# A change to a kernel

A Trainium2 kernel in raw Bass. Each change is traced through the code before it is run; then its result is given, and at the end why.

## The inputs

From the reference program:

~~~python
D_MODEL = 1024
BATCH = 1
SEQ = 128
DEPTH = 2
DEC_BATCH = 1
DEC_SEQ = 512
PAST_LEN = 128
GRID_W = 64
MIX_W = D_MODEL
N_HEADS = 4
QK_DIM = 64
V_DIM = 2 * QK_DIM
ATTN_W = N_HEADS * V_DIM
F_GROUPS = 4
F_CH = (MIX_W - ATTN_W) // F_GROUPS
FOURIER_W = F_GROUPS * F_CH
QK_W = N_HEADS * 2 * QK_DIM
IN_W = 2 * QK_W + ATTN_W + FOURIER_W
ROPE_THETA = 10000.0
Q_BLOCK = 128
D_FF = 2816
N_EXPERTS = 8
TOP_K = 2
D_FF_E = 1024
N_DENSE = (DEPTH + 1) // 2
N_MOE = DEPTH // 2
N_MOD = 6
EPS = 1e-6
kernel_name = "hybrid_diffattn_fnet_prefix_dit_step"
_drawn_inputs = setup_inputs
def setup_inputs(seed: int = 0) -> dict:
    key = jax.random.key(seed)
    ks = jax.random.split(key, 24)
    D = D_MODEL
    def nrm(k, shape, s):
        return jax.random.normal(k, shape, jnp.float32) * s
    return {
        "x_prompt": nrm(ks[0], (BATCH, SEQ, D), 1.0),
        "x_sample": nrm(ks[1], (DEC_BATCH, DEC_SEQ, D), 1.0),
        "cache_k": nrm(ks[2], (DEC_BATCH, DEPTH, PAST_LEN, N_HEADS, 2, QK_DIM), 1.0),
        "cache_v": nrm(ks[3], (DEC_BATCH, DEPTH, PAST_LEN, N_HEADS, V_DIM), 1.0),
        "c": nrm(ks[4], (DEC_BATCH, D), 1.0),
        "c_ctx": nrm(ks[5], (D,), 1.0),
        "g_attn_pre": 1.0 + nrm(ks[6], (DEPTH, D), 0.05),
        "g_attn_post": 1.0 + nrm(ks[7], (DEPTH, D), 0.05),
        "g_ffn_pre": 1.0 + nrm(ks[8], (DEPTH, D), 0.05),
        "g_ffn_post": 1.0 + nrm(ks[9], (DEPTH, D), 0.05),
        "w_ada": nrm(ks[10], (DEPTH, D, N_MOD * D), 0.5 * D ** -0.5),
        "b_ada": nrm(ks[11], (DEPTH, N_MOD * D), 0.01),
        "w_in": nrm(ks[12], (DEPTH, D, IN_W), D ** -0.5),
        "lam_params": nrm(ks[13], (DEPTH, 4, QK_DIM), 0.1),
        "g_subln": 1.0 + nrm(ks[14], (DEPTH, V_DIM), 0.05),
        "w_fnet": nrm(ks[15], (DEPTH, F_GROUPS, F_CH, F_CH), F_CH ** -0.5),
        "w_out": nrm(ks[16], (DEPTH, MIX_W, D), MIX_W ** -0.5),
        "w_gate": nrm(ks[17], (N_DENSE, D, D_FF), D ** -0.5),
        "w_up": nrm(ks[18], (N_DENSE, D, D_FF), D ** -0.5),
        "w_down": nrm(ks[19], (N_DENSE, D_FF, D), D_FF ** -0.5),
        "w_router": nrm(ks[20], (N_MOE, D, N_EXPERTS), D ** -0.5),
        "e_gate": nrm(ks[21], (N_MOE, N_EXPERTS, D, D_FF_E), D ** -0.5),
        "e_up": nrm(ks[22], (N_MOE, N_EXPERTS, D, D_FF_E), D ** -0.5),
        "e_down": nrm(ks[23], (N_MOE, N_EXPERTS, D_FF_E, D), D_FF_E ** -0.5),
    }
def setup_inputs(seed=0):
    import zlib
    import numpy as np
    out = dict(_drawn_inputs(seed))
    spreads = {}
    factors = {}
    for name, (base, spread) in spreads.items():
        noise = np.random.default_rng([zlib.crc32(name.encode()), seed]).standard_normal(out[name].shape)
        drawn = base * np.exp(spread * noise) if base else spread * noise
        out[name] = __import__('jax').numpy.asarray(drawn.astype(out[name].dtype))
    for name, factor in factors.items():
        out[name] = (out[name] * factor).astype(out[name].dtype)
    return out
~~~

## The kernel

This version passes the check below. Parts that the changes do not touch are left out, as marked.

~~~python
import math
from contextlib import ExitStack
import numpy as np
import concourse.bass as bass
from concourse import mybir
from concourse.alu_op_type import AluOpType as ALU
F32 = mybir.dt.float32
F32R = mybir.dt.float32r
U32 = mybir.dt.uint32
I32 = mybir.dt.int32
ACT = mybir.ActivationFunctionType
AX = mybir.AxisListType
D = 1024
KC = D // 128
L = 2
T_LAT, T_CTX, PAST = 512, 128, 128
T = T_LAT + T_CTX
NT = T // 128
# ... lines 19 to 23 left out
FIRST = 8
# ... lines 25 to 40 left out
def plan_units():
    units = [("ada", 0, u) for u in range(FIRST)]
# ... lines 43 to 57 left out
def stat_no(l, kind, t=0):
    if kind == "pre_a" and l == 0:
        return t + 1
    if kind == "sub":
        return l * 21 + 6
    base = {"post_a": 6 + 21 * l, "pre_f": 6 + 21 * l, "post_f": 16 + 21 * l, "pre_a": 16}[kind]
    if kind == "post_f" and l == L - 1:
        return base + t + 1
    if kind[:4] == "post":
        return base + max(2 * t - 1, 0) + 1
    return base + min(2 * t + 2, 2 * NT - 1) + 1
def stat_col(l, kind, t=0):
    return l * 40 + {"pre_a": 0, "sub": 20, "post_a": 5, "pre_f": 10, "post_f": 15}[kind] + t
# ... lines 71 to 85 left out
        before, k = self.total[b], self.per.get(b, 0) if self.i is not None else 0
# ... lines 87 to 89 left out
def build(nc, dram, out):
# ... lines 91 to 93 left out
    with ExitStack() as ctx:
        def sem(name):
            return ctx.enter_context(nc.semaphore(name))
# ... lines 97 to 171 left out
        rstd = sb("rstd", [128, L * 40])
# ... lines 173 to 213 left out
        x_wait = nc.dram_tensor("x_wait", (128, NT, D), F32, kind="Internal").ap()
# ... lines 215 to 220 left out
        raw_landed = [sem(f"raw_landed{s}") for s in range(RING)]
        wh_ready, wl_ready = sem("wh_ready"), sem("wl_ready")
        wl_first = sem("wl_first")
        sums_used = sem("sums_used")
        bank_full = [sem(f"bank_full{b}") for b in range(8)]
        bank_free = [sem(f"bank_free{b}") for b in range(8)]
        params_landed, x_landed = sem("params_landed"), sem("x_landed")
        cache_landed, stored = sem("cache_landed"), sem("stored")
        pool_const, pool_step = sem("pool_const"), sem("pool_step")
        cond_act, cond_ready = sem("cond_act"), sem("cond_ready")
        act_const = sem("act_const")
        dft_ready = sem("dft_ready")
        arow_ready, mod_ready, mul_ready = sem("arow_ready"), sem("mod_ready"), sem("mul_ready")
        ssq_ready, rstd_ready = sem("ssq_ready"), sem("rstd_ready")
        z_ready = sem("z_ready")
        nrm_v_ready, nrm_h_ready, hn_ready = sem("nrm_v_ready"), sem("nrm_h_ready"), sem("hn_ready")
        q_out, k_out, f_out, v_out = sem("q_out"), sem("k_out"), sem("f_out"), sem("v_out")
        rope_ready = sem("rope_ready")
        nmax_ready, exp_ready, a_ready, aT_ready = sem("nmax_ready"), sem("exp_ready"), sem("a_ready"), sem("aT_ready")
        o_ready = sem("o_ready")
        sub_v_ready, sub_h_ready, mxa_ready = sem("sub_v_ready"), sem("sub_h_ready"), sem("mxa_ready")
        m12_ready = sem("m12_ready")
        zh_ready, zl_ready = sem("zh_ready"), sem("zl_ready")
        mf_h_ready, mf_ready = sem("mf_h_ready"), sem("mf_ready")
        y_ready, x_ready = sem("y_ready"), sem("x_ready")
        gcol_ready, gate_ready = sem("gcol_ready"), sem("gate_ready")
        lam_v, lam_e = sem("lam_v"), sem("lam_e")
        sg_ready, hv_ready, hid_h_ready, hid_ready = sem("sg_ready"), sem("hv_ready"), sem("hid_h_ready"), sem("hid_ready")
# ... lines 249 to 255 stand in the diff
        yh_ready, yl_ready = sem("yh_ready"), sem("yl_ready")
        dve_step = sem("dve_step")
        act_step = sem("act_step")
        slot_ready = sem("slot_ready")
        fills = Fills()
        block = ctx.enter_context(nc.Block())
        vector_low = (0, 2, 4)
        def low_made(eng, n):
            if n in vector_low:
                eng.wait_ge(wl_first, n // 2 + 1)
            else:
                eng.wait_ge(wl_ready, n + 1)
        @block.tensor
        def _(pe):
            mm = nc.tensor.matmul
            def fill(key, b):
                before = fills.next(key, b)
                if not (isinstance(before, int) and before == 0):
                    pe.wait_ge(bank_free[b], before)
            def all_read():
                for b in range(8):
                    if fills.total[b]:
                        pe.wait_ge(bank_free[b], fills.total[b])
# ... lines 279 to 308 left out
            def turn_norm(l, kind, product):
                all_read()
                m = 2 * l + (kind == "pre_f")
                pe.wait_ge(z_ready, NT * (m + 1))
# ... lines 313 to 512 left out
            def hidden(l, key, n0, i, slots, k):
                for part, name in enumerate(("gate", "up")):
                    if key[0] == "first" and part == 0:
# ... lines 516 to 537 left out
            def dense():
# ... lines 539 to 541 left out
                hidden(l, ("first", l), n0, 0, [n0 % RING, (n0 + 1) % RING], 0)
# ... lines 543 to 558 left out
            def experts():
# ... lines 560 to 576 left out
                pe.wait_ge(sel_ready, 1)
# ... lines 578 to 654 left out
                pe.wait_ge(trips_ready, 1)
# ... lines 656 to 674 left out
            for u in range(FIRST):
# ... lines 676 to 678 left out
            ada_turn(FIRST - 1, 5)
            for l in range(L):
                turn_norm(l, "pre_a", first_products(unit_no["in", l, 0], [("in", l, 0), ("in", l, 1)]))
# ... lines 682 to 685 left out
                first = first_products(unit_no["gate", 0, 0], [(("first", 0), "gate", j) for j in range(2)])
                turn_norm(l, "pre_f", first if l == 0 else router_products)
                (dense, experts)[l]()
        def full(eng, key, i=0, back=0):
            b, first, k = fills.named[key]
            first -= back * k
            eng.wait_ge(bank_full[b], first + i * k if k else first)
        def multiplied(eng, n):
# ... lines 694 to 707 left out
            else:
                full(eng, (("body", l) if u else ("first", l), kind, 1), u - 1)
# ... lines 710 to 712 left out
        def _(sp):
            sp.dma_start(consts[:, :], dram["consts"]).then_inc(params_landed, 16)
            sp.dma_start(vcol[:, :, :], dram["vcol"]).then_inc(params_landed, 16)
            sp.dma_start(lamt[:, :, :], dram["lam"]).then_inc(params_landed, 16)
            sp.dma_start(w_rt[:, :, :], dram["w_router"]).then_inc(params_landed, 16)
            sp.dma_start(w_fn[:, :], dram["w_fnet"][0]).then_inc(params_landed, 16)
            def unit(n, i=0, k=0, slot=None):
                s = n % RING
                if k:
                    sp.wait_ge(wl_ready, n - RING + 1 + i * k)
                elif n >= RING:
                    low_made(sp, n - RING)
                src = dram["stream"][n] if not k else dram["stream"][bass.ds(n + i * k, 1)].rearrange("a p n -> p (a n)")
                sp.dma_start(raw[s][:, :], src).then_inc(raw_landed[s], 16)
            def expert(e, turn):
                for j in range(N_EU):
                    m = N_STATIC + j
                    sp.wait_ge(wl_ready, m - RING + 1 + turn * N_EU)
                    sp.dma_start(raw[m % RING][:, :], dram["stream"][bass.ds(m + e * N_EU, 1)].rearrange("a p n -> p (a n)")).then_inc(raw_landed[m % RING], 16)
# ... lines 732 to 735 left out
            sp.dma_start(x[:, :, :], dram["x"]).then_inc(x_landed, 16)
            for l in range(L):
                first = unit_no["in", l, 0]
                while n < first + RING + 1:
                    unit(n)
                    n += 1
                multiplied(sp, first)
                sp.dma_start(kT[:, :, T_LAT:T], dram["cache_k"][l]).then_inc(cache_landed, 16)
                sp.dma_start(vt[:, NT, :], dram["cache_v"][l]).then_inc(cache_landed, 16)
# ... lines 745 to 748 left out
                sp.wait_ge(k_out, H * (l + 1))
                sp.wait_ge(v_out, 2 * NT * (l + 1))
                sp.dma_start(out["new_k"][l], kT[:, :, T:T + T_CTX]).then_inc(stored, 16)
                sp.dma_start(out["new_v"][l], vt[:, 4, :]).then_inc(stored, 16)
                if l == 1:
                    sp.wait_ge(x_ready, 2 * NT)
                    sp.dma_start(w_fn[:, :], dram["w_fnet"][1]).then_inc(params_landed, 16)
                if l == 1:
                    break
                body = unit_no["gate", l, 0] + 2 + RING
                while n < body:
                    unit(n)
                    n += 1
                last = unit_no["down", l, N_BLK - 1]
                trips = (last - n) // RING
                with sp.Fori(0, trips) as i:
                    for j in range(RING):
                        unit(n + j, i, RING)
                n += trips * RING
                while n <= last:
                    unit(n)
                    n += 1
            while n < N_STATIC:
                unit(n)
                n += 1
            with sp.Fori(0, E) as e:
                expert(e, e)
            sp.wait_ge(trips_ready, 1)
            rounds = sp.value_load(trips_i[0:1, 1:2], min_val=1, max_val=ROUNDS)
            with sp.If(rounds > 1):
# ... lines 779 to 784 stand in the diff
            sp.wait_ge(stored, 16 * (2 * L + NT))
        @block.gpsimd
        def _(pool):
            nc.gpsimd.memset(ones[:, :], 1.0).then_inc(pool_const, 1)
            nc.gpsimd.memset(mhalf[:, :], -0.5).then_inc(pool_const, 1)
            pool.wait_ge(pool_const, 2)
            steps = [0]
            def split(n, i=0, k=0, count=1):
                s = n % RING
                pool.wait_ge(wh_ready, n + 1 + i * k)
                nc.gpsimd.tensor_tensor(wl[s][:, :], raw[s][:, :], wh[s][:, :].bitcast(F32), ALU.subtract).then_inc(wl_ready, count)
            def rsqrt(l, kind, width, no, count=1):
                c = stat_col(l, kind, no)
                pool.wait_ge(ssq_ready, stat_no(l, kind, no))
                nc.gpsimd.tensor_scalar(msq[:, c:c + count], ssq[:, c:c + count], 1.0 / width, EPS, ALU.mult, ALU.add).then_inc(pool_step, 1)
                steps[0] += 1
                pool.wait_ge(pool_step, steps[0])
                nc.gpsimd.tensor_tensor(rstd[:, c:c + count], msq[:, c:c + count], mhalf[:, 0:count], ALU.pow).then_inc(rstd_ready, 1)
            def two_norms(first, second):
                for t in range(NT + 1):
                    if t < NT:
                        rsqrt(*first, D, t)
                    if t:
                        rsqrt(*second, D, t - 1)
# ... lines 809 to 814 left out
            for l in range(L):
                if l == 0:
                    for n in range(1, FIRST):
                        if n not in vector_low:
                            split(n, count=1 + (n - 1 in vector_low))
                        if n == FIRST - 2:
                            for t in range(NT):
                                rsqrt(0, "pre_a", D, t)
                    n = FIRST
# ... lines 824 to 826 left out
                two_norms((l, "post_a"), (l, "pre_f"))
# ... lines 828 to 839 left out
                else:
                    for j in range(RING):
                        split(n + j)
                    full(pool, ("ht", 1, NT - 1))
                    nc.gpsimd.memset(eacc[:, :, :], 0.0).then_inc(acc_zero, 1)
                    pool.wait_ge(trips_ready, 1)
                    last = pool.value_load(trips_i[0:1, 2:3], min_val=E - 1, max_val=ROUNDS * E - 1)
                    with pool.Fori(0, last) as i:
                        for j in range(RING, N_EU + RING):
                            split(n + j, i, N_EU)
                    for j in range(RING, N_EU):
                        split(n + j, last, N_EU)
                if l + 1 < L:
                    two_norms((l, "post_f"), (l + 1, "pre_a"))
                else:
                    for t in range(NT):
                        rsqrt(l, "post_f", D, t)
        @block.scalar
        def _(act):
            chain = [0]
            def split(n, i=0, k=0):
                s = n % RING
                act.wait_ge(raw_landed[s], 16 * (n // RING + 1) + i * (16 * (k // RING)))
                if not k and n >= RING:
                    multiplied(act, n - RING)
                nc.scalar.copy(wh[s][:, :], raw[s][:, :]).then_inc(wh_ready, 1)
# ... lines 866 to 880 stand in the diff
                act.wait_ge(mul_ready, m + 1)
                for c in range(KC):
                    b = fills.named["turn", m, c][0]
                    full(act, ("turn", m, c))
                    if c >= 2:
                        act.wait_ge(hn_ready, KC * m + c - 1)
                    for cond, (lo, hi) in enumerate(((0, T_LAT), (T_LAT, T))):
                        nc.scalar.activation(nrm_v[:, c % 2, lo:hi], ps[:, b * BANK + lo:b * BANK + hi], ACT.Identity,
                                             bias=modc[:, l, sh * KC + c, cond:cond + 1], scale=mulc[:, m, c, cond:cond + 1]).then_inc(nrm_v_ready, 1)
                    act.wait_ge(nrm_v_ready, 2 * (KC * m + c + 1))
                    nc.scalar.copy(hn_h[:, c, :], nrm_v[:, c % 2, :]).then_inc(nrm_h_ready, 1)
                    act.nop().then_inc(bank_free[b], 1)
            n = 0
            def ahead(stage):
                nonlocal n
                while n < min(stage + RING, N_STATIC):
                    split(n)
                    n += 1
            act.wait_ge(params_landed, 80)
            cs = cond_s[:, :, :]
            vc = vcol[:, 0, V_C:V_C + 16].rearrange("p (a c) -> p c a", a=2)
            nc.scalar.activation(cs, vc, ACT.Silu).then_inc(cond_act, 1)
            act.wait_ge(cond_act, 1)
            nc.scalar.copy(cond_p[:, :, 0:2], cs).then_inc(cond_act, 1)
            nc.scalar.copy(dft_h[:, :], consts[:, 256:512]).then_inc(act_const, 1)
            nc.scalar.copy(rt_h[:, :, :], w_rt[:, :, :]).then_inc(act_const, 1)
            full(act, ("lam",))
            free(nc.scalar.activation(lame[:, :, :].rearrange("p l a -> p (l a)"), bank(0, 0, 2 * L), ACT.Exp), ("lam",))
            for u in range(FIRST):
                ahead(u)
                if u == 5:
# ... lines 912 to 917 stand in the diff
                for u in range(6):
                    ahead(n_in + u)
                    for j in range(2):
                        c = 2 * u + j
                        if c < 4:
                            full(act, ("in", l, c))
                            nc.scalar.copy(qT[:, c, :].rearrange("p (a n) -> p a n", a=2), pair(2 * (c % 4))).then_inc(q_out, 1)
                            act.wait_ge(q_out, H * l + c + 1)
                            act.nop().then_inc(bank_free[2 * (c % 4)], 1)
                        if c >= 8:
                            full(act, ("in", l, c))
                            nc.scalar.copy(fT[:, c - 8, :].rearrange("p (a n) -> p a n", a=2), pair(2 * (c % 4))).then_inc(f_out, 1)
                            act.wait_ge(f_out, G * l + c - 8 + 1)
                            act.nop().then_inc(bank_free[2 * (c % 4)], 1)
                for u in range(6, 8):
                    ahead(n_in + u)
                nu = n_in + 8
                def turned(s):
                    full(act, ("aT", l, s))
                    w = T if s % NT < 4 else 128
                    nc.scalar.copy(aT[:, s % 2, 0:w], bank(4, 0, w)).then_inc(aT_ready, 1)
                    act.wait_ge(aT_ready, 20 * l + s + 1)
                    act.nop().then_inc(bank_free[4], 1)
                for s in range(H * NT):
# ... lines 942 to 945 left out
                    for m in range(2):
# ... lines 947 to 950 left out
                        nc.scalar.activation(dst, src, ACT.Exp, bias=nmx[:, m:m + 1], scale=SCALE,
# ... lines 952 to 974 left out
                two_norms((l, "post_a"), (l, "pre_f"), junk2)
                norm_high(l, "pre_f")
# ... lines 977 to 979 left out
                def silu(key, i, first):
# ... lines 981 to 989 left out
                silu(("first", l), 0, True)
# ... lines 991 to 1013 left out
                two_norms((l, "post_f"), (l + 1, "pre_a"), junk)
            act.wait_ge(x_ready, 3 * NT)
            act.dma_start(x_wait, x[:, :, :]).then_inc(x_saved, 16)
# ... lines 1017 to 1041 left out
            act.wait_ge(x_saved, 16)
            act.wait_ge(trips_ready, 1)
            last = act.value_load(trips_i[0:1, 2:3], min_val=E - 1, max_val=ROUNDS * E - 1)
            sums = 3 * L
            def turn(i, more):
# ... lines 1047 to 1052 left out
                    act.nop().then_inc(bank_free[2 * (q % 2)], 1)
                    exp_split((3, 5, 8, 11)[q], i)
                    if q < EXP_BLK - 1 or more:
                        full(act, ("exp", "up", q), i)
                        exp_split((4, 6, 9, N_EU)[q], i)
                    if q:
                        act.wait_ge(sums_used, sums + q + i * (EXP_BLK - 1))
                    if 0 < q < EXP_BLK - 1:
                        exp_split((None, 7, 10)[q], i)
                    act.wait_ge(ehv_ready, q + 1 + i * EXP_BLK)
                    nc.scalar.copy(ehid_h[:, :, :], esg[:, :, :]).then_inc(ehid_h_ready, 1)
                if more:
                    exp_split(N_EU + 1, i)
                picked("next", range(0, KC // 2), i)
                act.wait_ge(gslot_ready, 1 + i)
                for st in range(2):
                    for hf in range(2):
                        full(act, ("y", st, hf), i)
                        nc.scalar.activation(y_h[:, st, hf * 512:(hf + 1) * 512], bank(4 + 2 * st + hf, 0, 512), ACT.Copy,
                                             scale=gslot[:, st:st + 1]).then_inc(yh_ready, 1)
                if more:
                    exp_split(N_EU + 2, i)
                picked("next", range(KC // 2, KC), i)
            with act.Fori(0, last) as i:
# ... lines 1077 to 1083 stand in the diff
        @block.vector
        def _(dve):
            v = nc.vector
            chain = [0]
            def link(ins):
                chain[0] += 1
                ins.then_inc(dve_step, 1)
                dve.wait_ge(dve_step, chain[0])
            def ada_row(l, u):
                full(dve, ("ada_row", l, u))
                b = fills.named["ada_row", l, u][0]
                v.tensor_copy(arow[:, :], ps[0:4, b * BANK:b * BANK + COLS]).then_inc(arow_ready, 1)
                dve.wait_ge(arow_ready, 24 * l + u + 1)
                dve.nop().then_inc(bank_free[b], 1)
            def ada_col(l, u):
                full(dve, ("ada_col", l, u))
                b = fills.named["ada_col", l, u][0]
                v.tensor_tensor(modc[:, l, 2 * u:2 * u + 2, :], bank(b, BANK - 4, BANK).rearrange("p (j a) -> p j a", j=2),
                                vcol[:, l, V_BADA + 2 * u:V_BADA + 2 * u + 2].unsqueeze(2).broadcast_to([128, 2, 2]),
                                ALU.add).then_inc(mod_ready, 1)
                dve.wait_ge(mod_ready, 24 * l + u + 1)
                dve.nop().then_inc(bank_free[b], 1)
            def modulation(l, kind):
                m = 2 * l + (kind == "pre_f")
                sc, vg = (SC_A, V_GAPRE) if kind == "pre_a" else (SC_F, V_GFPRE)
# ... lines 1109 to 1132 stand in the diff
                def drain_o(s):
                    h, t = divmod(s, NT)
                    full(dve, ("o", l, s))
                    v.tensor_copy(o_all[:, t, h * V:(h + 1) * V], bank(6, 0, V)).then_inc(o_ready, 1)
                    dve.wait_ge(o_ready, 21 * l + s + 1)
                    dve.nop().then_inc(bank_free[6], 1)
                for s in range(H * NT):
                    t = s % NT
                    w = T if t < 4 else T_CTX
                    full(dve, ("score", l, s))
                    if t < 4:
                        src = ps[:, 0:4 * BANK].rearrange("p (m a n) -> p m a n", m=2, a=2)[:, :, :, 0:HALF]
                        link(v.tensor_reduce(smx[:, :], src, AX.XY, ALU.max))
                    else:
                        src = ps[:, 0:4 * BANK].rearrange("p (m n) -> p m n", m=2)[:, :, 0:T_CTX]
                        link(v.tensor_reduce(smx[:, :], src, AX.X, ALU.max))
                    v.tensor_scalar(nmx[:, :], smx[:, :], -SCALE, None, ALU.mult).then_inc(nmax_ready, 1)
                    dve.wait_ge(exp_ready, 40 * l + 2 * s + 2)
                    link(v.reciprocal(rsum[:, :], ssum[:, :]))
                    link(v.tensor_scalar(rneg[:, :], rsum[:, 1:2], nlam[:, l:l + 1], None, ALU.mult))
                    p0, p1 = probs[:, s % 2, 0, 0:w], probs[:, s % 2, 1, 0:w]
                    link(v.tensor_scalar(p0, p0, rsum[:, 0:1], None, ALU.mult))
                    v.scalar_tensor_tensor(out=p0, in0=p1, scalar=rneg[:, 0:1], in1=p0, op0=ALU.mult, op1=ALU.add).then_inc(a_ready, 1)
                    for a in range(ADA_STEPS[l][t]):
# ... lines 1157 to 1168 left out
            def fourier(l):
                for i in range(2):
# ... lines 1171 to 1173 left out
                    v.tensor_scalar(m12[:, :, i, :], bank(i, 0, 512).rearrange("p (g e) -> p g e", g=G),
                                    1.0 if i == 0 else -1.0, None, ALU.mult).then_inc(m12_ready, 1)
# ... lines 1176 to 1178 left out
                link(v.tensor_tensor(o_sq[:, :, :], o_all[:, :, :], o_all[:, :, :], ALU.mult))
                c = stat_col(l, "sub")
                v.tensor_reduce(ssq[:, c:c + 20], o_sq[:, :, :].rearrange("p t (h e) -> p (t h) e", h=H), AX.X, ALU.add).then_inc(ssq_ready, 1)
                dve.wait_ge(ssq_ready, stat_no(l, "sub"))
# ... lines 1183 to 1190 left out
                dve.wait_ge(rstd_ready, stat_no(l, "sub"))
                o3 = o_all[:, :, :].rearrange("p t (h e) -> p (t h) e", h=H)
                v.tensor_tensor(o3, o3, rstd[:, c:c + 20].unsqueeze(2).broadcast_to([128, 20, V]), ALU.mult).then_inc(o_ready, 1)
# ... lines 1194 to 1196 left out
                for h in range(H):
# ... lines 1198 to 1200 left out
                    v.tensor_scalar(sub_v[:, h % 2, :], bank(2 * h, 0, T), gsub[:, l:l + 1], None, ALU.mult).then_inc(sub_v_ready, 1)
# ... lines 1202 to 1211 left out
                    dve.wait_ge(mf_ready, 2 * G * l + g + 1)
                    dve.nop().then_inc(bank_free[g], 1)
                dve.wait_ge(mf_h_ready, 5 * l + 5)
                v.tensor_tensor(mx_l[:, 4:8, T_LAT:T], bank(4, 0, 512).rearrange("p (g n) -> p g n", g=4),
                                mx_h[:, 4:8, T_LAT:T].bitcast(F32), ALU.subtract).then_inc(mf_ready, 4)
                dve.wait_ge(mf_ready, 2 * G * (l + 1))
                dve.nop().then_inc(bank_free[4], 1)
            def gate_column(g):
                l, f = divmod(g, 2)
                vec, gain = ((GT_A, V_GAPOST), (GT_F, V_GFPOST))[f]
                v.tensor_tensor(gcol[:, :, :], modc[:, l, vec * KC:(vec + 1) * KC, :],
                                vcol[:, l, gain:gain + KC].unsqueeze(2).broadcast_to([128, KC, 2]), ALU.mult).then_inc(gcol_ready, 1)
            def gate_rows(g):
                for cond in range(2):
                    for hf in range(2):
                        full(dve, ("gate_bc", g, cond, hf))
                        v.tensor_copy(gate_bc[:, cond, hf * 512:(hf + 1) * 512], bank(4 + 2 * cond + hf, 0, 512)).then_inc(gate_ready, 1)
                dve.wait_ge(gate_ready, 4 * (g + 1))
                for b in range(4, 8):
                    dve.nop().then_inc(bank_free[b], 1)
            def residual(l, kind, t):
                r = 2 * l + (kind == "post_f")
                y = eacc if (l, kind) == (1, "post_f") else acc
                dve.wait_ge(rstd_ready, stat_no(l, kind, t))
# ... lines 1236 to 1241 stand in the diff
                    full(dve, (key, "up", j), i)
                    view = sg[:, j, :].rearrange("p (a n) -> p a n", a=2)
                    v.tensor_tensor(view, view, pair(2 * j), ALU.mult).then_inc(hv_ready, 1)
                dve.wait_ge(hv_ready, 2 + (i * 2 + 2 if k else 0))
                dve.nop().then_inc(bank_free[0], 1)
                dve.nop().then_inc(bank_free[2], 1)
            def low_hidden(l, i, k):
                for j in range(2):
                    dve.wait_ge(hid_h_ready, j + 1 + (i * 2 + 2 if k else 0))
                    v.tensor_tensor(hid_l[:, j, :], sg[:, j, :], hid_h[:, j, :].bitcast(F32), ALU.subtract).then_inc(hid_ready, 1)
            def add_down(l, key, i, k, rs):
                for r in rs:
                    t, hf = divmod(r, 2)
                    full(dve, (key, "down", r), i)
                    a = acc[:, t, hf * 512:(hf + 1) * 512]
                    v.tensor_tensor(a, a, bank(4 + r % 4, 0, 512), ALU.add).then_inc(bank_free[4 + r % 4], 1)
            def route():
                full(dve, ("router",))
                v.tensor_copy(lgT[:, :].rearrange("p (a n) -> p a n", a=2), pair(0)[0:E]).then_inc(lgT_ready, 1)
                dve.wait_ge(lgT_ready, 1)
                dve.nop().then_inc(bank_free[0], 1)
                full(dve, ("logits",))
                link(v.tensor_copy(logit[:, :, :].rearrange("p t e -> p (t e)"), bank(0, 0, NT * E)))
                dve.nop().then_inc(bank_free[0], 1)
# ... lines 1266 to 1276 left out
                link(v.tensor_tensor(g12[:, :, 1], g12[:, :, 0], gexp[:, :], ALU.mult))
                link(v.tensor_tensor(gates[:, :, :], sel[:, :, :], g12[:, :, 0:1].broadcast_to([128, NT, E]), ALU.mult))
                link(v.tensor_tensor(pos[:, :, :], gsel[:, :, :], g12[:, :, 1:2].broadcast_to([128, NT, E]), ALU.mult))
# ... lines 1280 to 1284 left out
                v.tensor_tensor(tsel[:, :], csel[:, NT - 1, :], sel[:, NT - 1, :], ALU.add).then_inc(sel_ready, 1)
# ... lines 1286 to 1290 left out
                link(v.tensor_tensor(pos[:, :, :], pos[:, :, :], sel[:, :, :], ALU.mult))
# ... lines 1292 to 1301 left out
                link(v.tensor_scalar(trips_f[:, 0:1], trips_f[:, 1:2], float(E), None, ALU.mult))
# ... lines 1303 to 1306 left out
                v.tensor_copy(trips_i[:, :], trips_f[:, :]).then_inc(trips_ready, 1)
# ... lines 1308 to 1321 left out
            def experts():
# ... lines 1323 to 1325 left out
                dve.wait_ge(trips_ready, 1)
                trips = dve.value_load(trips_i[0:1, 0:1], min_val=E, max_val=ROUNDS * E)
                with dve.Fori(0, trips) as i:
                    for q in range(EXP_BLK):
# ... lines 1330 to 1332 left out
                        v.tensor_tensor(sg2, sg2, bank(2 * (q % 2) + 1, 0, 2 * SLOTS), ALU.mult).then_inc(ehv_ready, 1)
# ... lines 1334 to 1349 left out
                        dve.wait_ge(ehid_h_ready, q + 1 + i * EXP_BLK)
                        v.tensor_tensor(ehid_l[:, :, :], esg[:, :, :], ehid_h[:, :, :].bitcast(F32), ALU.subtract).then_inc(ehid_ready, 1)
                        if q == 0:
                            v.tensor_copy(slot_c[:, :], slot_x[:, :, bass.ds(i + 1, 1)].rearrange("p t a -> p (t a)")).then_inc(slot_ready, 1)
                            v.tensor_copy(gate_c[:, :], gate_x[:, :, bass.ds(i + 1, 1)].rearrange("p t a -> p (t a)")).then_inc(slot_ready, 1)
                            dve.wait_ge(slot_ready, 2 + i * 2)
                            for t in range(NT):
                                ins = v.tensor_scalar(pick[:, t, :], iota_s, slot_c[:, t:t + 1], None, ALU.is_equal)
                            ins.then_inc(pick_ready, 1)
                    picked("next", range(0, KC // 2), i)
                    for st in range(2):
                        for hf in range(2):
                            b = 4 + 2 * st + hf
                            r = 2 * st + hf
                            dve.wait_ge(yh_ready, r + 1 + i * 4)
                            v.scalar_tensor_tensor(out=y_l[st][:, hf * 512:(hf + 1) * 512], in0=bank(b, 0, 512), scalar=gslot[:, st:st + 1],
                                                   in1=y_h[:, st, hf * 512:(hf + 1) * 512].bitcast(F32), op0=ALU.mult, op1=ALU.subtract).then_inc(yl_ready, 1)
                            dve.wait_ge(yl_ready, r + 1 + i * 4)
                            dve.nop().then_inc(bank_free[b], 1)
                    picked("next", range(KC // 2, KC), i)
                    for r in range(2 * NT):
                        t, hf = divmod(r, 2)
                        full(dve, ("scatter", r), i)
# ... lines 1373 to 1379 stand in the diff
            v.tensor_tensor(lam2[:, :, :], lt[:, :, :, 0], lt[:, :, :, 1], ALU.mult).then_inc(lam_v, 1)
            dve.wait_ge(cond_act, 2)
            v.tensor_tensor(cond_p[:, :, 2:4], cond_s[:, :, :], cond_p[:, :, 0:2].bitcast(F32), ALU.subtract).then_inc(cond_ready, 1)
            dve.wait_ge(act_const, 2)
            v.tensor_tensor(dft_l[:, :], consts[:, 256:512], dft_h[:, :].bitcast(F32), ALU.subtract).then_inc(dft_ready, 1)
            v.tensor_tensor(rt_l[:, :, :], w_rt[:, :, :], rt_h[:, :, :].bitcast(F32), ALU.subtract).then_inc(dft_ready, 1)
            dve.wait_ge(bank_free[0], 1)
            link(v.tensor_tensor(nlam[:, :], lame[:, :, 1], lame[:, :, 0], ALU.subtract))
            for l in range(L):
                lam_init = 0.8 - 0.6 * math.exp(-0.3 * l)
                link(v.tensor_scalar(nlam[:, l:l + 1], nlam[:, l:l + 1], -lam_init, None, ALU.add))
                link(v.tensor_scalar(gsub[:, l:l + 1], vcol[:, l, V_SUB:V_SUB + 1], 1.0 - lam_init, None, ALU.mult))
            def low_first(n):
                dve.wait_ge(wh_ready, n + 1)
                v.tensor_tensor(wl[n % RING][:, :], raw[n % RING][:, :], wh[n % RING][:, :].bitcast(F32), ALU.subtract).then_inc(wl_first, 1)
# ... lines 1395 to 1404 stand in the diff
                ada_col(0, u)
            modulation(0, "pre_a")
            for l in range(L):
                norm_low(l, "pre_a")
                for c in range(4, 8):
                    b = 2 * (c % 4)
                    full(dve, ("in", l, c))
                    v.tensor_copy(kT[:, c - 4, 0:HALF], bank(b, 0, HALF)).then_inc(dve_step, 1)
                    v.tensor_copy(kT[:, c - 4, HALF:T_LAT], bank(b + 1, 0, T_LAT - HALF)).then_inc(dve_step, 1)
                    chain[0] += 2
                    dve.wait_ge(dve_step, chain[0])
                    v.tensor_copy(kT[:, c - 4, T:T + T_CTX], bank(b + 1, T_LAT - HALF, HALF)).then_inc(k_out, 1)
                    dve.wait_ge(k_out, H * l + c - 3)
                    dve.nop().then_inc(bank_free[b], 1)
                for c in range(2 * H):
                    full(dve, ("rot", l, c))
                    a = (qT if c % 2 == 0 else kT)[:, c // 2, 0:T_LAT]
                    link(v.tensor_tensor(rope_t[:, :], bank(c, 0, T_LAT), sin_r, ALU.mult))
                    dve.nop().then_inc(bank_free[c], 1)
                    link(v.tensor_tensor(a, a, cos_r, ALU.mult))
                    v.tensor_tensor(a, a, rope_t[:, :], ALU.add).then_inc(rope_ready, 1)
                    dve.wait_ge(rope_ready, 2 * H * l + c + 1)
                for u in range(2):
                    for t in range(NT):
                        full(dve, ("val", l, u, t))
                        v.tensor_copy(vt[:, t, u * 256:(u + 1) * 256], bank((5 * u + t) % 8, 0, 256)).then_inc(v_out, 1)
                        dve.wait_ge(v_out, 2 * NT * l + 5 * u + t + 1)
                        dve.nop().then_inc(bank_free[(5 * u + t) % 8], 1)
                attention(l)
                fourier(l)
                modulation(l, "pre_f")
                def mixed(hf, t):
                    full(dve, ("mix", l, hf, t))
                    b = (5 * hf + t) % 8
                    v.tensor_copy(acc[:, t, hf * 512:(hf + 1) * 512], bank(b, 0, 512)).then_inc(y_ready if hf else dve_step, 1)
                    if hf == 0:
                        chain[0] += 1
                        dve.wait_ge(dve_step, chain[0])
                    else:
                        dve.wait_ge(y_ready, NT * 2 * l + t + 1)
# ... lines 1445 to 1451 stand in the diff
                    route()
                    experts()
                    for t in range(NT):
                        residual(1, "post_f", t)
                    break
                gate_rows(1)
                nb = N_BLK
                dve.wait_ge(sg_ready, 2)
                products(l, ("first", l), 0, 0)
                low_hidden(l, 0, 0)
                dve.wait_ge(acc_zero, 1)
                with dve.Fori(0, nb - 1) as i:
                    dve.wait_ge(sg_ready, 4 + i * 2)
                    products(l, ("body", l), i, 1)
                    add_down(l, ("body", l), i, 1, range(2 * NT))
                    low_hidden(l, i, 1)
                modulation(l + 1, "pre_a")
                def summed(t):
                    rs = (2 * t, 2 * t + 1)
                    add_down(l, ("last", l), 0, 0, rs)
# ... lines 1472 to 1478 stand in the diff
def shape_constants():
    c, s = dft(128)
    rot = np.zeros((128, 128), np.float32)
    for d in range(128):
        b, r = divmod(d, 16)
        if b % 2 == 0:
            rot[d + 16, d] = -1.0
        else:
            rot[d - 16, d] = 1.0
    grid_w, half = 64, QK // 2
    inv = (1.0 / (np.float32(10000.0) ** (np.arange(0, half, 2, dtype=np.float32) / np.float32(half)))).astype(np.float32)
    pos = np.arange(T_LAT)
    tabs = []
    for p in (pos // grid_w, pos % grid_w):
        a = p.astype(np.float32)[:, None] * inv[None, :]
        tabs += [a, a]
    ang = np.concatenate(tabs, axis=1)
    ang = np.concatenate([ang, ang], axis=1).T
    iota = np.tile(np.concatenate([np.arange(8), np.arange(SLOTS)]).astype(np.float32), (128, 1))
    tri = np.triu(np.ones((128, 128), np.float32), 1)
    sel = np.zeros((128, 2), np.float32)
    for r in range(4):
        sel[r, r % 2] = 1.0
    consts = np.concatenate([np.eye(128, dtype=np.float32), rot, c, s, np.cos(ang), np.sin(ang), iota, tri, sel], axis=1)
# ... lines 1503 to 1520 left out
    for n, (kind, l, u) in enumerate(units):
# ... lines 1522 to 1567 left out
~~~

## The check

Each version is built for the chip and then run in the instruction-level simulator with its race detector on. The run must end, and the outputs must be finite and agree with the reference within bounds. A version can fail by a data race, a semaphore race, a deadlock, NaN or inf, wrong values, a read of memory that it has not written, or a refusal by the build. The simulator fills memory that was never written with NaN and refuses most reads of bytes that still belong to an earlier tile.

## Change 1, to the kernel above

~~~diff
--- before.py
+++ after.py
@@ -249,7 +249,8 @@
         acc_zero = sem("acc_zero")
         lgT_ready, gexp_ready = sem("lgT_ready"), sem("gexp_ready")
         ht_ready = sem("ht_ready")
-        sel_ready, trips_ready, x_saved, x_back = sem("sel_ready"), sem("trips_ready"), sem("x_saved"), sem("x_back")
+        sel_ready, trips_ready, x_saved = sem("sel_ready"), sem("trips_ready"), sem("x_saved")
+        x_back = [sem(f"x_back{t}") for t in range(NT)]
         pick_ready, pickT_ready, gslot_ready = sem("pick_ready"), sem("pickT_ready"), sem("gslot_ready")
         xg_act, xg_dve = sem("xg_act"), sem("xg_dve")
         esg_ready, ehv_ready, ehid_h_ready, ehid_ready = sem("esg_ready"), sem("ehv_ready"), sem("ehid_h_ready"), sem("ehid_ready")
@@ -779,6 +780,9 @@
                 with sp.Fori(1, rounds) as r:
                     with sp.Fori(0, E) as e:
                         expert(e, r * E + e)
+            sp.wait_ge(y_ready, 4 * NT)
+            for t in range(NT):
+                sp.dma_start(x[:, t, :], x_wait[:, t, :]).then_inc(x_back[t], 16)
             for t in range(NT):
                 sp.wait_ge(x_ready, NT * 3 + t + 1)
                 sp.dma_start(out["y"][:, t, :], x[:, t, :]).then_inc(stored, 16)
@@ -866,15 +870,21 @@
             def square(l, kind, src, t, to):
                 c = stat_col(l, kind, t)
                 nc.scalar.activation(to[:, t, :], src[:, t, :], ACT.Square, accum_out=ssq[:, c:c + 1]).then_inc(ssq_ready, 1)
+            def normalise(l, kind, t):
+                act.wait_ge(rstd_ready, stat_no(l, kind, t))
+                c = stat_col(l, kind, t)
+                nc.scalar.activation(z[:, t, :], x[:, t, :], ACT.Copy, scale=rstd[:, c:c + 1]).then_inc(z_ready, 1)
             def two_norms(first, second, to):
                 r = 2 * first[0] + (first[1] == "post_f")
-                for t in range(NT + 1):
+                for t in range(NT + 2):
                     if t < NT:
                         act.wait_ge(y_ready, NT * r + t + 1)
                         square(*first, acc, t, to)
-                    if t:
+                    if 1 <= t <= NT:
                         act.wait_ge(x_ready, NT * r + t)
                         square(*second, x, t - 1, to)
+                    if t >= 2:
+                        normalise(*second, t - 2)
             def norm_high(l, kind):
                 m = 2 * l + (kind == "pre_f")
                 sh = SH_A if kind == "pre_a" else SH_F
@@ -912,6 +922,8 @@
                     act.wait_ge(x_landed, 16)
                     for t in range(NT):
                         square(0, "pre_a", x, t, junk)
+            for t in range(NT):
+                normalise(0, "pre_a", t)
             for l in range(L):
                 n_in = unit_no["in", l, 0]
                 norm_high(l, "pre_a")
@@ -1077,7 +1089,6 @@
                 turn(i, True)
             turn(last, False)
             act.wait_ge(y_ready, 4 * NT)
-            act.dma_start(x[:, :, :], x_wait).then_inc(x_back, 16)
             for t in range(NT):
                 c = stat_col(1, "post_f", t)
                 nc.scalar.activation(junk2[:, t, :], eacc[:, t, :], ACT.Square, accum_out=ssq[:, c:c + 1]).then_inc(ssq_ready, 1)
@@ -1109,24 +1120,17 @@
                 link(v.tensor_scalar(mulc[:, m, :, :], modc[:, l, sc * KC:(sc + 1) * KC, :], 1.0, None, ALU.add))
                 v.tensor_tensor(mulc[:, m, :, :], mulc[:, m, :, :],
                                 vcol[:, l, vg:vg + KC].unsqueeze(2).broadcast_to([128, KC, 2]), ALU.mult).then_inc(mul_ready, 1)
-            def normalise(l, kind, t):
-                dve.wait_ge(rstd_ready, stat_no(l, kind, t))
-                c = stat_col(l, kind, t)
-                v.tensor_scalar(z[:, t, :], x[:, t, :], rstd[:, c:c + 1], None, ALU.mult).then_inc(z_ready, 1)
             def norm_low(l, kind):
                 m = 2 * l + (kind == "pre_f")
                 for c in range(KC):
                     dve.wait_ge(nrm_h_ready, KC * m + c + 1)
                     v.tensor_tensor(hn_l[:, c, :], nrm_v[:, c % 2, :], hn_h[:, c, :].bitcast(F32), ALU.subtract).then_inc(hn_ready, 1)
-            def tail(first, second, produce):
-                r = 2 * first[0] + (first[1] == "post_f")
-                for t in range(NT + 2):
+            def tail(l, kind, produce):
+                for t in range(NT + 1):
                     if t < NT:
                         produce(t)
-                    if 1 <= t <= NT:
-                        residual(*first, t - 1)
-                    if t >= 2:
-                        normalise(*second, t - 2)
+                    if t:
+                        residual(l, kind, t - 1)
             def attention(l):
                 col = None
                 todo = [(0, u) for u in range(8, 24)] + [(1, u) for u in range(8)] if l == 0 else [(1, u) for u in range(8, 24)]
@@ -1236,6 +1240,8 @@
                 c = stat_col(l, kind, t)
                 link(v.scalar_tensor_tensor(out=y[:, t, :], in0=y[:, t, :], scalar=rstd[:, c:c + 1],
                                             in1=gate_bc[:, 0 if t < 4 else 1, :], op0=ALU.mult, op1=ALU.mult))
+                if r == 3:
+                    dve.wait_ge(x_back[t], 16)
                 v.tensor_tensor(x[:, t, :], x[:, t, :], y[:, t, :], ALU.add).then_inc(x_ready, 1)
             def products(l, key, i, k):
                 for j in range(2):
@@ -1373,7 +1379,6 @@
                         a = eacc[:, t, hf * 512:(hf + 1) * 512]
                         v.tensor_tensor(a, a, bank(r % 4, 0, 512), ALU.add).then_inc(bank_free[r % 4], 1)
                 dve.drain().then_inc(y_ready, NT)
-                dve.wait_ge(x_back, 16)
             params = 80
             dve.wait_ge(params_landed, params)
             lt = lamt[:, :, :].rearrange("p l (a b) -> p l a b", a=2)
@@ -1395,10 +1400,6 @@
             low_first(0)
             low_first(2)
             for u in range(FIRST):
-                if u == FIRST - 1:
-                    dve.wait_ge(x_landed, 16)
-                    for t in range(NT):
-                        normalise(0, "pre_a", t)
                 ada_row(0, u)
                 if u == 1:
                     low_first(4)
@@ -1445,7 +1446,7 @@
                     dve.nop().then_inc(bank_free[b], 1)
                 for t in range(NT):
                     mixed(0, t)
-                tail((l, "post_a"), (l, "pre_f"), lambda t: mixed(1, t))
+                tail(l, "post_a", lambda t: mixed(1, t))
                 gate_column(2 * l + 1)
                 norm_low(l, "pre_f")
                 if l == 1:
@@ -1472,7 +1473,7 @@
                     for r in rs:
                         dve.wait_ge(bank_free[4 + r % 4], fills.named[(("last", l), "down", r)][1])
                     dve.nop().then_inc(y_ready, 1)
-                tail((l, "post_f"), (l + 1, "pre_a"), summed)
+                tail(l, "post_f", summed)
 def dft(n):
     j = np.outer(np.arange(n), np.arange(n)) % n
     return (np.cos(2 * np.pi * j / n) / math.sqrt(n)).astype(np.float32), (np.sin(2 * np.pi * j / n) / math.sqrt(n)).astype(np.float32)
~~~

### Trace

1. Diff, hunk by hunk.
 - Semaphores: `x_back` becomes a list of NT=5.
 - sync: after the expert loads, it waits `y_ready` 4*NT and issues five DMAs `x_wait[:, t, :]` to `x[:, t, :]`, each adding 16 to `x_back[t]`.
 - scalar: gains `normalise` (reads x and rstd, writes z, increments `z_ready`). `two_norms` runs NT+2 trips. Five `normalise(0, "pre_a", t)` calls follow the FIRST loop. Its single x_back DMA goes.
 - vector: loses `normalise`; `tail` becomes `tail(l, kind, produce)` with NT+1 trips. `residual` waits `x_back[t]` at r == 3. The block wait on `x_back` after the experts goes, as do the u==7 block with its `x_landed` wait and the old tail arguments.

2. Is the new scalar instruction legal? `nc.scalar.activation(z..., x..., ACT.Copy, scale=rstd[:, c:c + 1])` has a [128,1] SBUF scale. The kernel already uses that form for `y_h` with `scale=gslot[:, st:st+1]`. The Trainium skill's ScalarE page says scale may be a per-partition pointer and that the engine computes in FP32, one fused multiply-add. The result is x*rstd, as the vector multiply gave.

3. Start-up: who has written x and rstd? At u==5 scalar waits `x_landed` 16 and squares five tiles, so ssq_ready is 5. At n == FIRST-2 = 6 pool runs five rsqrts, with waits of 1..5, giving rstd_ready 1..5. Scalar's `normalise(0,"pre_a",t)` waits `stat_no` = t+1 = 1..5. Tile 4 waits 5, which only pool's fifth rsqrt meets.

4. Can that start-up wait close a cycle? Before n=6's rsqrts pool needs `wh_ready` 7. Scalar has run `ahead(7)` by then, which splits every n below 7+RING, so wh_ready is past 7. Those splits wait on units up to 6 being multiplied. Units up to 6 need pool's splits up to 6, vector's low halves 0, 2, 4, and vector's `ada_row`/`ada_col`. Vector no longer waits for rstd in that loop, so the removed block only loosens it. The next scalar work, `norm_high`, waits `mul_ready` 1, which vector reaches without z. No cycle appears here.

5. `two_norms`, layer 0 (post_a, pre_f), r=0. Scalar's ssq order is post0=7, post1=8, pre0=9, post2=10, pre1=11, and so on to pre4=16. Pool's order for rstd is the same.
 - t=0: y_ready 1, square post0.
 - t=1: y_ready 2, square post1; x_ready 1, square pre0.
 - t=2: y_ready 3, square post2; x_ready 2, square pre1; normalise 0 waits `6+min(2,9)+1` = 9. Pool needs ssq 9, already issued.
 - t=5: x_ready 5, square pre4; normalise 3 waits 6+8+1=15.
 - t=6: normalise 4 waits 6+min(10,9)+1=16, the last count.

6. Vector against it: `tail` does mixed 0; mixed 1, residual 0 (rstd 7); mixed 2, residual 1 (rstd 8); mixed 3. Scalar at t=3 wants y_ready 4, made after residual 1, whose rstd 8 needs ssq 8 from scalar's t=1. Residual 2 needs `6+3+1`=10, ssq 10 from scalar's t=2, issued before normalise 0. Normalise 0 needs 9 only. The waits always point backwards.

7. Layer 0 post_f into layer 1 pre_a: base 16, r=1. post_f 0 waits 17, pre_a 0 waits 19 and pre_a 4 waits 26, the same pattern with y_ready 6..10 and x_ready 6..10. Layer 1 post_a/pre_f has base 27 and r=2, and ends at 37. x_ready is then 15, matching `act.wait_ge(x_ready, 3 * NT)`. Scalar passes a last trip of 6 normally.

8. z: could a scalar write overtake PE's reads of the previous z? Before the next z write scalar has run `norm_high`, which waits `full(act, ("turn", m, c))` for all 8 chunks, the matmuls that take z. If `junk` or `junk2` shares space with z, row t-1's square precedes its normalise, because the rstd wait follows that square's ssq increment. Other aliases of z are in unprinted allocations. As for vector's earlier work, scalar's x_ready wait follows a vector completion.

9. z_ready count: 5 per norm, all now by scalar. PE waits `NT * (m + 1)` = 5, 10, 15, 20. Norms are pre_a0, pre_f0, pre_a1, pre_f1: 4*5 = 20. One engine increments, so no mixed counts.

10. x: may residual overwrite x[:, t] while scalar's normalise still reads it? Residual r+1 waits for rstd of a statistic made from acc, which comes from PE products after `turn_norm` waited z_ready for all five. z_ready is attached to the normalise itself, so the read is complete. Residual 0's write over the first load is also behind `x_landed`: scalar waited it, then z_ready, PE, vector. The removed vector wait on `x_landed` is thereby covered.

11. Restore of x. Does sync read `x_wait` before it is written? Scalar waits `x_saved` 16 before any `turn`; vector's drain comes after it waits `yh_ready` from those turns. The drain adds NT: y_ready was 5+5+5=15, becoming 20 = 4*NT. Sync waits 20, so save precedes restore. The DMA page's rule that a dependent DMA needs the earlier one's full completion is met through x_saved.

12. Does anything still use x's space at y_ready 20? The old scalar DMA stood behind the same wait of 20. Vector has by then waited for all ten scatter products, and those consume y_h and y_l. Scalar's last `picked("next", ...)` writes are matched by vector's own `picked("next", ...)` before the scatter; the body of `picked` and x's aliases are not printed, so this cannot be settled further. Issue order on the scalar queue would not have proved completion either.

13. Residual r=3: it scales eacc, then `dve.wait_ge(x_back[t], 16)`, then reads and writes x[:, t, :]. The first part touches eacc, rstd and gate_bc only. Each x_back[t] gets exactly one 16, so no two DMAs share a count. x_back[4] is filled by the last DMA alone.

14. Sync's place: the new lines are at the outer indentation, outside `sp.If(rounds > 1)`, hence run for one round too. Output waits x_ready 16..20, which need residuals, which need x_back issued earlier on sync. Expert loads before it need only wl_ready. The store of x[:, t] follows its residual. `stored` remains 16*(2*L+NT).

15. Build matters: slices [128, 1024] match on both sides. Four more semaphores on the printed list stay within the 256 on the core, of which some are reserved. All printed calls of `tail` have the new form, and no printed vector call of `normalise` remains.

16. Weighing: no printed line fails. The riskiest new access is sync's write of x after the experts, closed by `sp.wait_ge(y_ready, 4 * NT)` behind vector's drain, and by `x_back[t]` on the reader. The next riskiest is scalar's z write, closed by the `full` waits on turn. The residual doubt is in unprinted aliases. The forecast is that the version passes.

Verdict before the run: it passes the check (chance of passing: 86 in 100).

### Result

The version passed the check.

## Why change 1 passed

A near version failed with a semaphore race:

~~~text
SemaphoreRace: DVE (I-12096) waits for semaphore $177 x_back >= 16, which can be met by SP (I-7810) (incremented it to 16) and also by SP (I-7814) (incremented it to 80): on hardware the wait may pass after either.
~~~

From that version to this one:

~~~diff
--- before.py
+++ after.py
@@ -250,5 +250,6 @@
         lgT_ready, gexp_ready = sem("lgT_ready"), sem("gexp_ready")
         ht_ready = sem("ht_ready")
-        sel_ready, trips_ready, x_saved, x_back = sem("sel_ready"), sem("trips_ready"), sem("x_saved"), sem("x_back")
+        sel_ready, trips_ready, x_saved = sem("sel_ready"), sem("trips_ready"), sem("x_saved")
+        x_back = [sem(f"x_back{t}") for t in range(NT)]
         pick_ready, pickT_ready, gslot_ready = sem("pick_ready"), sem("pickT_ready"), sem("gslot_ready")
         xg_act, xg_dve = sem("xg_act"), sem("xg_dve")
@@ -782,5 +783,5 @@
             sp.wait_ge(y_ready, 4 * NT)
             for t in range(NT):
-                sp.dma_start(x[:, t, :], x_wait[:, t, :]).then_inc(x_back, 16)
+                sp.dma_start(x[:, t, :], x_wait[:, t, :]).then_inc(x_back[t], 16)
             for t in range(NT):
                 sp.wait_ge(x_ready, NT * 3 + t + 1)
@@ -1241,5 +1242,5 @@
                                             in1=gate_bc[:, 0 if t < 4 else 1, :], op0=ALU.mult, op1=ALU.mult))
                 if r == 3:
-                    dve.wait_ge(x_back, 16 * (t + 1))
+                    dve.wait_ge(x_back[t], 16)
                 v.tensor_tensor(x[:, t, :], x[:, t, :], y[:, t, :], ALU.add).then_inc(x_ready, 1)
             def products(l, key, i, k):
~~~

The easiest place to break is the restore of `x`. One DMA has become five that can be in flight together, and residual `r == 3` starts on tile 0 before the rest must have landed. What keeps it right is `.then_inc(x_back[t], 16)`, paired with `dve.wait_ge(x_back[t], 16)`. Each semaphore receives one increment of 16, from the DMA that writes the tile about to be read.

The near version put all five on one `x_back`, reaching 80, and waited for `16 * (t + 1)`. Its message says the wait for 16 can be met by I-7810 (to 16) and also by I-7814 (to 80). These are likely the DMAs of tiles 0 and 4. The DMA page of the Trainium skill gives the rule: DMAs are unordered across the 16 engines, and increments of a later DMA can fill the count of an earlier one, so each in-flight slot needs its own semaphore. Message and page agree. The old kernel had one DMA on `x_back`, so its wait for 16 was sound.

The restore itself starts behind `sp.wait_ge(y_ready, 4 * NT)`, which vector's drain completes after `x_saved` was waited for on scalar. The moved `normalise` keeps `z_ready` at 5 per norm, and its waits of 9 to 16 in the first `two_norms` name statistics already squared.

The trace in hindsight. The forecast was right. Step 13 decided it: each `x_back[t]` gets exactly one 16. Step 10 is false for r+1 = 3: "a statistic made from acc". There the square reads `eacc`; acc holds for residuals 0, 1 and 2. Step 14 is false in "Expert loads before it need only wl_ready": the extra rounds also stand behind `sp.wait_ge(trips_ready, 1)`. Neither changes the outcome. Steps 8 and 12 rested partly on left-out lines: aliases of `z`, `x`, `junk` and `junk2`, and the body of `picked`. The pass settles these doubts for the simulator's check; chip behaviour is not run.

To carry over. When one DMA is split into several whose parts are waited for one by one, check that each part in flight has its own semaphore; a rising threshold, short of the total, on one shared by parts in flight together does not identify which part landed.
